# A change to a kernel

A Trainium2 kernel in raw Bass. Each change is traced through the code before it is run; then its result is given, and at the end why.

## The inputs

From the reference program:

~~~python
D_MODEL = 1024
BATCH = 1
SEQ = 512
DEPTH = 2
GRID_W = 64
CTX_LEN = 256
N_MIXERS = 2
N_FNET_LAYERS = (DEPTH + 1) // 2
N_RWKV_LAYERS = DEPTH // 2
N_VRES_LAYERS = N_RWKV_LAYERS - 1
FNET_GROUPS = 4
FNET_GROUP_DIM = D_MODEL // FNET_GROUPS
HEAD_SIZE = 64
N_HEADS = D_MODEL // HEAD_SIZE
D_DECAY_LORA = 64
D_AAA_LORA = 64
D_MV_LORA = 32
D_GATE_LORA = 128
N_DIRS = 2
N_EXPERTS = 16
D_EXPERT = 1024
CAPACITY_FACTOR = 2
NORM_EPS = 1e-6
LNX_EPS = 64e-5
HEAD_DIM = 64
N_GROUP_HEADS = 4
GROUP_WIDTH = N_GROUP_HEADS * HEAD_DIM
MIX_WIDTH = 4 * GROUP_WIDTH
MLA_Q_RANK = 256
MLA_KV_RANK = 128
MLA_NOPE = 64
MLA_ROPE = 32
MLA_V = 64
SWA_KV_HEADS = 2
SWA_WINDOW = 128
IDX_HEADS = 8
IDX_DIM = 32
DSA_TOPK = 256
FOX_HEADS = 4
D_FF = 4 * D_MODEL
ROPE_THETA = 10000.0
Q_BLOCK = 128
EPS = 1e-6
IN_WIDTH = sum(IN_SPLITS)
_drawn_inputs = setup_inputs
def setup_inputs(seed=0):
    out = dict(first_inputs(seed))
    for name, value in second_inputs(seed + 1).items():
        if name != "x":
            out[name + "_2"] = value
    return out
def setup_inputs(seed=0):
    import zlib
    import numpy as np
    out = dict(_drawn_inputs(seed))
    spreads = {}
    factors = {'ada_b': 3.033,
     'fnet_bo': 7.535,
     'rw_w1': 3.38,
     'rw_w2': 3.361,
     'rw_lnx_b': 8.0,
     'mla_q_norm_2': 8.0,
     'mla_kv_norm_2': 5.794,
     'swa_sinks_2': 8.0,
     'fox_b_f_2': 3.88}
    for name, (base, spread) in spreads.items():
        noise = np.random.default_rng([zlib.crc32(name.encode()), seed]).standard_normal(out[name].shape)
        drawn = base * np.exp(spread * noise) if base else spread * noise
        out[name] = __import__('jax').numpy.asarray(drawn.astype(out[name].dtype))
    for name, factor in factors.items():
        out[name] = (out[name] * factor).astype(out[name].dtype)
    return out
~~~

## The kernel

This version passes the check below. Parts that the changes do not touch are left out, as marked.

~~~python
import concourse.bass as bass
from concourse import mybir
from contextlib import ExitStack, contextmanager
import itertools
import math
import numpy as np
D = 1024
KT = D // 128
NX, NC = 512, 256
NE = 16
CAPX, CAPC = 2 * NX // NE, 2 * NC // NE
FILL = CAPX + CAPC
HALF = 512
RING = 3
ADA_SLABS, FNET_SLABS, EXPERT_SLABS, RWKV_SLABS, LAYER_SLABS = 12, 3, 6, 9, 24
# ... lines 16 to 20 left out
HEADS = 4
# ... lines 22 to 26 left out
_n = 0
# ... lines 28 to 33 left out
_n = 0
# ... lines 35 to 42 left out
_n = 0
# ... lines 44 to 48 left out
FN = {}
_n = 0
for _name, _w in [("C", 2 * 129), ("S", 2 * 128), ("cx", 2 * 257), ("cc", 129), ("sx", 2 * 255), ("sc", 127), ("alt", 386), ("w128", 1024)]:
    FN[_name] = (_n, _n + _w)
# ... lines 53 to 163 left out
AT_BANK, AT_FREE = {}, {}
# ... lines 165 to 180 left out
        self.order, self.last = order, 0
    def next(self, *name):
        at = place_in(self.order, name)
        n, self.last = at - self.last, at
        assert n > 0, name
        return n
    def one(self, *name):
        n = self.next(*name)
        assert n == 1, name
        return n
    def rest(self):
        n, self.last = len(self.order) - self.last, 0
# ... lines 193 to 197 left out
    def at(self, more=0):
# ... lines 199 to 211 left out
}
XS_BANK = {"xs0": 2, "xs1": 3, "xsc0": 0, "xsc1": 1}
# ... lines 214 to 222 stand in the diff
    True: {
        "g0x": (4, "dve", "ys0", 1), "g0c": (5, "dve", "ys0", 1), "u0x": (2, "dve", "sc1", 1), "u0c": (3, "dve", "sc1", 1),
# ... lines 225 to 244 left out
class Side:
# ... lines 246 to 250 left out
        self.first = False
    def add(self, name):
        self.t[name].n += 1
        return 1
# ... lines 255 to 270 left out
    def slot(self):
        name = self.source()
        return self.t[name].n % RING + (RING if name == "more" else 0)
    def landed(self):
        turn = self.t[self.source()]
        v = 16 * (turn.n // RING + 1)
        for i, per in turn.loops:
            v = i * (16 * per // RING) + v
        return v
    def next_slab(self):
        at = self.slot()
        self.t[self.source()].n += 1
        return (self.K.first_ring if self.first else self.K.ring)[at]
    @contextmanager
    def loop(self, name, turns):
        first = {k: t.n for k, t in self.t.items()}
# ... lines 287 to 297 left out
def build(nc, slabs_d, vecs_d, tabs1_d, tabs2_d, aux_d, lora_d, x_d, ctx_d, out_d, kv_d):
# ... lines 299 to 303 left out
    with stack:
        def sb(name, shape):
            return stack.enter_context(nc.sbuf_tensor(name, shape, f32))
        def sem(name):
            return stack.enter_context(nc.semaphore(name))
        ring = [sb(f"ring{s}", [128, KT, HALF]) for s in range(RING)]
        resx, resc = sb("resx", [128, KT, NX]), sb("resc", [128, KT, NC])
        hx, hc = sb("hx", [128, KT, NX]), sb("hc", [128, KT, NC])
        vecs, tabs1 = sb("vecs_sb", [128, NVEC]), sb("tabs1_sb", [128, NTAB1])
        mod = sb("mod", [128, 2, 6, KT, 2])
# ... lines 314 to 316 left out
        work = sb("work", [128, WORK])
        PB = stack.enter_context(nc.psum_tensor("bank", [128, 8, 512], f32))
        P = [PB[:, i, :] for i in range(8)]
        slab_loaded = [sem(f"slab_loaded{s}") for s in range(2 * RING)]
# ... lines 321 to 324 left out
        norm_dve, norm_act, norm_pe, norm_pool = (sem(n) for n in ("norm_dve", "norm_act", "norm_pe", "norm_pool"))
# ... lines 326 to 333 left out
        ad_pe, ad_dve, ad_act, x_loaded, context_loaded, waves_loaded = (sem(n) for n in ("ad_pe", "ad_dve", "ad_act", "x_loaded", "context_loaded", "waves_loaded"))
        rt_pe, rt_dve, rt_act, places_loaded = (sem(n) for n in ("rt_pe", "rt_dve", "rt_act", "places_loaded"))
        xs_filled, xs_drained, xs_drained_act = (sem(n) for n in ("xs_filled", "xs_drained", "xs_drained_act"))
        slab_used, filled, drained, fed, mix_used = (sem(n) for n in ("slab_used", "filled", "drained", "fed", "mix_used"))
        asked, answered, tables_loaded, aux_loaded, stored = (sem(n) for n in ("asked", "answered", "tables_loaded", "aux_loaded", "stored"))
# ... lines 339 to 341 left out
        def vec(name):
            return vecs[:, VEC[name][0]:VEC[name][1]]
# ... lines 344 to 353 left out
        def flat(t):
            return t[:, :, :].rearrange("p a b -> p (a b)")
        ident, ones, headones = tab("ident"), tab("ones"), tab("headones")
# ... lines 357 to 361 left out
        rwp = vec("rwp").rearrange("p (q j) -> p q j", q=KT + 1)
        router = vec("router").rearrange("p (l k e) -> p l k e", l=2, k=KT)
        layer2 = vec("layer2").rearrange("p (l j) -> p l j", l=2)
        segx = (resx, hx, NX, 0)
        segc = (resc, hc, NC, 1)
        sqx, sqc = cut(work, 0, KT, NX), cut(work, KT * NX, KT, NC)
        rstd = cut(work, KT * (NX + NC), NX + NC)
# ... lines 369 to 376 stand in the diff
        AO, o = cut(work, o, 3, 4 * 128), o + 12 * 128
# ... lines 378 to 381 left out
        w128, o = cut(work, o, D), o + D
        assert o <= 16384
        ux, uc = cut(work, 16384, KT, NX), cut(work, 16384 + KT * NX, KT, NC)
        wsum = [cut(work, 16384 + 4096 * q, 8, HALF) for q in range(2)]
        o = 16384 + 8192
        nyq, o = cut(work, o, KT, 2), o + 2 * KT
        ghalf, o = cut(work, o, KT, 2), o + 2 * KT
        ngate, o = cut(work, o, KT, 2), o + 2 * KT
# ... lines 390 to 399 left out
        slot, o = cut(work, o, 768), o + 768
# ... lines 401 to 412 left out
        index = stack.enter_context(nc.sbuf_tensor("index", [128, 2], mybir.dt.uint32))
# ... lines 414 to 418 left out
        token_places = flat(pickx)
        best, best_place = slot[0:48, 0:CAPX], slot[0:48, CAPX:2 * CAPX]
        places_x, gates_x, places_c, gates_c = (slot[:, 2 * CAPX + NE // 2 * q:2 * CAPX + NE // 2 * (q + 1)] for q in range(4))
        before = KT * (NX + NC) + NX + NC
        wide_router, before = cut(work, before, 2, KT, 32), before + 2 * KT * 32
        logit_shift, before = cut(work, before, 6, NE), before + 6 * NE
        less_shift, before = work[0:NE, before:before + 2], before + 2
        token_root, before = cut(work, before, 6), before + 6
        assert before <= 8192
        expert_strips = expert_rows
        sums_d = kv_d[1, 0:KT].rearrange("q p t -> (q p t)").rearrange("(n d) -> n d", d=D)
        all_rows_d = kv_d[:, :].rearrange("l q p t -> (l q p t)").rearrange("(n d) -> n d", d=D)
        sum_rows = htok[:, 2:6, :]
        assert o - 2 * D <= WORK - RING * KT * HALF
        xsTc = cut(left, 0, KT, 2 * CAPC)
        gactc, hidc = cut(expert_rows, 0, 2, HALF // 2), expert_rows[:, HALF:HALF + HALF // 2]
        hidTc, o = cut(work, o, KT, 2 * CAPC), o + KT * 2 * CAPC
        putc, o = cut(work, o, NC), o + NC
        ysc, o = cut(work, o, 2, HALF // 2), o + HALF
# ... lines 438 to 442 left out
        K.ring = ring + [cut(work, WORK - (RING - q) * KT * HALF, KT, HALF) for q in range(RING)]
# ... lines 444 to 529 left out
        S, o = cut(work, o, HEADS, NX), o + HEADS * NX
# ... lines 531 to 535 left out
        of, rows_b = o2, {}
# ... lines 537 to 567 left out
        spread, o = cut(tabs1, o, 256), o + 256
# ... lines 569 to 604 left out
        def ex_count(order, l, i, name, first=0):
# ... lines 606 to 616 left out
        def rt_done(engine, name):
            order, count = {"pe": (RT_PE, rt_pe), "dve": (RT_DVE, rt_dve), "act": (RT_ACT, rt_act)}[engine]
            return count, place_in(order, (name,))
# ... lines 620 to 650 left out
        def level_banks(kind, g):
            b = {"H": (0, 4), "HT": (2, 6), "last": (2, 0)}[kind][g]
# ... lines 653 to 656 left out
        FIRST_PRE = (P[6], P[7]), (P[4], P[5])
        lv_dve, lv_act, lv_pool = (sem(n) for n in ("lv_dve", "lv_act", "lv_pool"))
# ... lines 659 to 669 stand in the diff
                at = n % (2 * RING)
                sp.dma_start(K.ring[at].rearrange("p a b -> p (a b)") if at >= RING else flat(ring[at]), slabs_d[first]).then_inc(slab_loaded[at], 16)
            def load_first(n, first):
                at = (n - ADA_SLABS - FNET_SLABS) % (2 * RING)
                sp.dma_start(K.first_ring[at].rearrange("p a b -> p (a b)") if at > RING else flat(K.first_ring[at]), slabs_d[first]).then_inc(slab_loaded[at], 16)
            def single(first, last, apart):
                for n in range(first, last):
                    sp.wait_ge(slab_used, n + 1 - apart)
                    load(n + RING)
            def experts(l, first, apart):
                others = {1: ("act", "g0"), 3: ("dve", "hid0"), 5: ("act", "g1"), 7: ("dve", "hid1"), 10: ("dve", "ys0"), 11: ("dve", "ys1")}
                def pair(i, last=False):
                    by_pe = 0
                    for q in range(12):
# ... lines 684 to 689 left out
                        else:
                            by_pe += 1
                            sp.wait_ge(slab_used, i * 6 + (first - apart + by_pe))
# ... lines 693 to 697 left out
                pair(NE // 2 - 1, True)
            for n in range(RING):
                load(n)
            e0 = ADA_SLABS + FNET_SLABS + LATE_SLABS
            m0 = e0 + NE * EXPERT_SLABS
            r0 = m0 + LATEST_SLABS
            e1 = r0 + RWKV_SLABS
# ... lines 705 to 724 stand in the diff
            sp.wait_ge(*rt_done("dve", "rows"))
            sp.dma_start(token_places, tabs1_d[:, TAB1["places"][0]:TAB1["places"][1]]).then_inc(places_loaded, 16)
            for n in range(f0, e0):
                sp.wait_ge(slab_used, n + 1)
                if n == f0 + RING:
                    sp.wait_ge(gathered, 32)
                load_first(n + 2 * RING, n + 2 * RING)
# ... lines 732 to 760 left out
            sp.wait_ge(slab_used, r0 + 7 - 48)
# ... lines 762 to 771 left out
        def _(pe):
# ... lines 773 to 793 left out
            def kept_warm(b, n, width=512):
                for _ in range(n):
                    pe.matmul(b[:, 0:width], ident, tabs1[:, 0:width], start=True, stop=True)
# ... lines 797 to 807 left out
            def dense(segs, first=None, again=None):
                pe.wait_ge(slab_loaded[me.slot()], me.landed())
# ... lines 810 to 820 left out
                pe.drain().then_inc(slab_used, 1)
# ... lines 822 to 827 left out
            ad = Steps(AD_PE)
            pe.wait_ge(tables_loaded, 32)
            def ada_slab(n):
                pe.wait_ge(slab_loaded[me.slot()], me.landed())
                w = me.next_slab()
                q = n % 4
                for k in range(KT):
                    for g in range(4):
                        m = mm(P[7][32 * g:32 * g + 32, 128 * q:128 * q + 128], cs[:, k, :], w[:, k, 128 * g:128 * g + 128], k, KT)
                if q == 3:
                    m.then_inc(ad_pe, ad.one("summed", n // 4))
                pe.drain().then_inc(slab_used, 1)
            def ada_turned(g):
                pe.wait_ge(*ad_done("act", "copied", g))
                if g:
                    pe.wait_ge(*ad_done("dve", "mod", g - 1))
                for q in range(4):
                    m = pe.transpose(P[6][:, 128 * q:128 * q + 128], adarow[:, (4 * g + q) * 128:(4 * g + q + 1) * 128], ident)
                m.then_inc(ad_pe, ad.one("turned", g))
            def late_slab(n):
                pe.wait_ge(slab_loaded[me.slot()], me.landed())
                w = me.next_slab()
                bank, q = (P[4], n) if n < 4 else (P[5], n - 4) if n < 6 else (P[2], n - 6) if n < 10 else (P[4], n - 10)
# ... lines 851 to 855 left out
                pe.drain().then_inc(slab_used, 1)
# ... lines 857 to 867 left out
            m.then_inc(ad_pe, ad.one("sums"))
# ... lines 869 to 871 left out
            pe.wait_ge(fed, me.next("fed"))
# ... lines 873 to 885 stand in the diff
                        pe.wait_ge(drained, me.reused())
                    b = me.next_bank()
                    name, wide_ = ("S", 128) if part is AO else ("C", 129)
                    for q in range(2):
                        for k in range(2):
                            kt = 4 * pair + 2 * q + k
                            if i == 0:
                                shifted(kt)
                            if i == 4:
# ... lines 895 to 911 stand in the diff
                mm(b[0:n, 0:257], of(AN)[0:2, :], fn("alt")[0:2, 0:257], 0, 3)
# ... lines 913 to 916 left out
            for g in range(4):
                for part in range(2):
# ... lines 919 to 923 left out
                    else:
                        mm(b[:, 0:255], AO[:, 0, 128 * g:128 * g + 128], fn("sx", 0, 255), 0, 2)
                        mm(b[:, 0:255], AO[0:127, 1, 128 * g:128 * g + 128], fn("sx", 1, 255)[0:127, :], 1, 2)
# ... lines 927 to 942 stand in the diff
            def raw_logits(tiles):
                pe.wait_ge(norm_dve, me.t["nd"].at(max(tiles) + 1))
                for h, b, n, j in ((resx, P[4], NX, 0), (resc, P[5], NC, 1)):
                    for k in tiles:
                        s = 32 * (k % 4)
# ... lines 948 to 963 stand in the diff
                    b = me.next_bank()
                    n = 386 if part == 0 else 382
# ... lines 966 to 972 stand in the diff
            added_squares(1, [(sqx, P[6], NX), (sqc, P[7], NC)])
            raw_logits(range(4, KT)).then_inc(rt_pe, rt.one("raw"))
# ... lines 975 to 977 left out
            def first_routing():
# ... lines 979 to 994 left out
                m.then_inc(rt_pe, rt.one("root"))
                pe.wait_ge(*rt_done("dve", "rows"))
                for tt in range(6):
                    m = mm(P[5][:, tt * NE:(tt + 1) * NE], expert_strips[:, tt * 128:(tt + 1) * 128], tab("strips"), 0, 1)
                m.then_inc(rt_pe, rt.one("logits"))
                for j in range(4, 6):
                    token_rows(j)
                pe.wait_ge(*rt_done("dve", "soft"))
# ... lines 1003 to 1009 left out
                m.then_inc(rt_pe, rt.one("gates"))
# ... lines 1011 to 1015 left out
                pe.wait_ge(*rt_done("dve", "best"))
                def spread(b, at, rows, count, table, places):
# ... lines 1018 to 1022 left out
                spread(P[7], 0, of_x, CAPX, best_place, x_places)
                spread(P[7], 32, of_c, CAPC, best_place, c_places).then_inc(rt_pe, rt.one("index"))
                spread(P[6], 8, of_x, CAPX, best, x_places)
# ... lines 1026 to 1032 stand in the diff
                else:
                    second_routing()
# ... lines 1035 to 1073 left out
            def first_experts_or_second(l, ctx):
                me.doubled = True
                def slab():
                    pe.wait_ge(slab_loaded[me.slot()], me.landed())
# ... lines 1078 to 1090 left out
                def experts(i, by_dma=False):
                    def bank(name):
                        b, engine, step, before = EX_BANK["last" if ctx and not by_dma and name[0] == "s" else ctx][name]
# ... lines 1094 to 1180 left out
                    for half in range(2):
# ... lines 1182 to 1194 left out
                        if ctx:
                            ba, bb = bank(f"sc{half}a"), bank(f"sc{half}b")
                            for c in range(2):
                                for q, b in ((0, ba), (1, bb)):
                                    rows = slice(64 * q, 64 * q + 64)
# ... lines 1200 to 1256 left out
            def banks(p, *name, after=()):
# ... lines 1258 to 1260 left out
                for engine in ("dve", "act", "pool"):
                    order = {"dve": RK_DVE, "act": RK_ACT, "pool": RK_POOL}[engine]
                    last = max(((-step[1], place_in(order, step[2:])) for step in list(after) + freed if step[0] == engine), default=None)
# ... lines 1264 to 1529 left out
            with me.loop("layer", 2) as l:
# ... lines 1531 to 1746 left out
                for c in range(2):
# ... lines 1748 to 1754 left out
                    for j in range(4):
                        pe.wait_ge(slab_loaded[me.slot()], me.landed())
# ... lines 1757 to 1766 left out
        def _(act):
            me = Side(act, K)
            t = me.t
            def tile_square(k, segs, wait=True):
                if wait:
                    act.wait_ge(norm_dve, me.next("nd"))
                for res, sq in segs:
                    m = act.activation(sq[:, k, :], res[:, k, :], ACT.Square)
                m.then_inc(norm_act, me.add("na"))
            def tile_squares(segs, wait=True):
                for k in range(KT):
                    tile_square(k, segs, wait)
# ... lines 1779 to 1792 left out
            both = [(resx, sqx), (resc, sqc)]
            act.wait_ge(tables_loaded, 32)
            act.wait_ge(fed, 1)
            act.activation(cs[:, :, 0:2], vec("c").rearrange("p (k j) -> p k j", j=2), ACT.Silu)
            act.drain().then_inc(answered, me.add("answered"))
            act.preload_act_table_set("natural_log_exp_and_others")
            ad = Steps(AD_ACT)
            def ada_copied(g):
                act.wait_ge(*ad_done("pe", "summed", g))
                act.activation(adarow[:, 512 * g:512 * g + 512], P[7][:, :], ACT.Copy).then_inc(ad_act, ad.one("copied", g))
            act.wait_ge(x_loaded, 16)
            for k in range(4):
                for half in range(2):
                    tile_square(k + 4 * half, [(resx, sqx0)], wait=False)
            act.wait_ge(*ad_done("pe", "sums"))
            for at, b, n in ((0, P[4], NX), (NX, P[5], NC)):
                act.activation(rstd[:, at:at + n], b[:, 0:n], ACT.Ln, bias=tiny, scale=1.0 / D)
            act.drain()
            act.activation(rstd[:, :], rstd[:, :], ACT.Exp, scale=-0.5).then_inc(norm_act, me.add("na"))
            ada_copied(0)
            act.wait_ge(*ad_done("dve", "mod", 0))
            for k in range(KT):
                act.activation(hx[:, k, 0:256], hx[:, k, 0:256], ACT.Identity, bias=mod[:, 0, 0, k, 0:1], scale=ghalf[:, k, 0:1])
                act.activation(hx[:, k, 257:512], hx[:, k, 257:512], ACT.Copy, scale=ghalf[:, k, 0:1]).then_inc(norm_act, me.add("na"))
            me.t["nd"].n += KT
            ada_copied(1)
            act.wait_ge(asked, me.next("asked"))
            for k in range(KT):
# ... lines 1821 to 1828 stand in the diff
                act.activation(late[first // LATE_SLABS][:, first % LATE_SLABS:first % LATE_SLABS + n, :].rearrange("p a b -> p (a b)"), bank[:, 0:128 * n], ACT.Copy).then_inc(late_copied, 1)
            def first_routing():
                rt = Steps(RT_ACT)
                act.wait_ge(*rt_done("pe", "root"))
                act.activation(token_root, P[6][:, 0:6 * NE].rearrange("p (t e) -> p t e", e=NE)[:, :, 0], ACT.Copy)
                act.drain().then_inc(rt_act, rt.one("root"))
                def token_rows(j):
                    tt, half = divmod(j, 2)
                    act.wait_ge(tok_filled, j + 1)
                    act.activation(htok[:, tt, 512 * half:512 * half + 512], P[j % 4][:, :], ACT.Copy, scale=token_root[:, tt:tt + 1]).then_inc(tok_drained, 1)
                for j in range(3):
                    token_rows(j)
                act.wait_ge(*rt_done("dve", "less"))
                act.activation(aff, aff, ACT.Exp).then_inc(rt_act, rt.one("exp"))
# ... lines 1843 to 1858 left out
            def second_routing():
                l, tiles = 1, 4
                act.wait_ge(asked, me.next("asked"))
# ... lines 1862 to 1864 left out
                for j in range(2 * tiles):
                    tt, half = divmod(j, 2)
                    act.wait_ge(tok_filled, 12 * l + j + 1)
                    act.activation(htok[:, tt, 512 * half:512 * half + 512], P[1 + j % 4][:, :], ACT.Copy).then_inc(tok_drained, 1)
# ... lines 1869 to 1933 left out
            def copied(p, dst, src, *name, scale=1.0):
# ... lines 1935 to 1949 left out
            def key_factors(p, d):
                pair = p + 1 if d == 0 else p
# ... lines 1952 to 2114 left out
            with me.loop("layer", 2) as l:
# ... lines 2116 to 2120 left out
                def copied(dst, src, *name, scale=1.0):
# ... lines 2122 to 2221 left out
            for k in range(KT):
                act.wait_ge(norm_dve, me.next("nd"))
                act.dma_start(out_d[128 * k:128 * k + 128, :], hx[:, k, :]).then_inc(stored, 16)
            act.wait_ge(stored, 16 * KT)
        @block.vector
        def _(v):
# ... lines 2228 to 2231 left out
            def tt(out, a, b, op):
                v.tensor_tensor(out, a, b, op)
# ... lines 2234 to 2240 left out
            def bc(x, *shape):
                return x.to_broadcast(list(shape))
# ... lines 2243 to 2258 left out
            ad = Steps(AD_DVE)
            v.wait_ge(context_loaded, 16)
            tt(sqc0, resc[:, :, :], resc[:, :, :], ALU.mult)
            v.drain()
            v.tensor_tensor(sqc0[:, 0:4, :], sqc0[:, 0:4, :], sqc0[:, 4:8, :], ALU.add).then_inc(ad_dve, ad.one("context"))
            for k in range(4):
                v.wait_ge(norm_act, 2 * k + 2)
                v.tensor_tensor(sqx0[:, k, :], sqx0[:, k, :], sqx0[:, k + 4, :], ALU.add).then_inc(ad_dve, ad.one("added", k))
# ... lines 2267 to 2278 stand in the diff
                tt(mods[:, 16 * g:16 * g + 16, :], P[6][:, :].rearrange("p (q r) -> p q r", r=32)[:, :, 0:2],
                   bc(vec("ada_b")[:, 16 * g:16 * g + 16].unsqueeze(2), 128, 16, 2), ALU.add)
                v.drain()
            def gained(j):
                m = mod[:, 0, 3 * j + 1, :, :]
                return v.scalar_tensor_tensor(m, m, 1.0, bc(norm_g[:, 0, j, :].unsqueeze(2), 128, KT, 2), ALU.add, ALU.mult)
            modulation(0)
            gained(0)
# ... lines 2287 to 2293 stand in the diff
            tt(nyq, nyq, mod[:, 0, 0, :, :], ALU.add)
            for k in range(KT):
                v.tensor_scalar(hc[:, k, 0:128], hc[:, k, 0:128], ghalf[:, k, 1:2], mod[:, 0, 0, k, 1:2], ALU.mult, ALU.add)
                v.tensor_scalar(hc[:, k, 129:256], hc[:, k, 129:256], ghalf[:, k, 1:2], None, ALU.mult).then_inc(norm_dve, me.add("nd"))
            me.first_bank()
            me.width = 6
            for pair in range(2):
                for _, _, n, part, j in FN_TILES:
                    v.wait_ge(filled, me.next("filled"))
                    b = me.next_bank()
                    w = 256 if part is AO else 258
# ... lines 2305 to 2314 stand in the diff
            for g in range(4):
                for dst, n in ((FE, 386), (FO, 382)):
                    v.wait_ge(filled, me.next("filled"))
                    b = me.next_bank()
                    v.tensor_copy(dst[:, g, :], b[:, 0:n]).then_inc(drained, 1)
# ... lines 2320 to 2333 stand in the diff
            for f in range(KT):
                if f == 4:
                    v.wait_ge(*rt_done("pe", "spread"))
# ... lines 2337 to 2342 stand in the diff
                    for res, n, j, at in ((resx, NX, 0, 0), (resc, NC, 1, (257, 255)[part])):
                        half = n // 2
                        first, last = res[:, f, part:half + 1 - part], res[:, f, n - 1:half:-1]
                        near = b[:, at:at + half + 1 - 2 * part]
                        far = near[:, 1:half] if part == 0 else near
                        v.scalar_tensor_tensor(first, near, mod[:, 0, 2, f, j:j + 1], first, ALU.mult, ALU.add)
# ... lines 2349 to 2353 left out
            def first_routing():
                me.t["na"].n += KT + 1
                v.wait_ge(norm_act, me.t["na"].at())
                v.wait_ge(*rt_done("pe", "raw"))
                v.tensor_tensor(expert_strips[:, 0:NX], P[4][:, :], rstd[:, 0:NX], ALU.mult)
                v.tensor_tensor(expert_strips[:, NX:768], P[5][:, 0:NC], rstd[:, NX:768], ALU.mult).then_inc(rt_dve, rt.one("rows"))
                v.memset(left[0:48, 0:NX], -1.0)
                v.wait_ge(*rt_done("pe", "logits"))
# ... lines 2362 to 2365 left out
                v.tensor_tensor(aff, aff, bc(amax.unsqueeze(2), 128, 6, NE), ALU.subtract).then_inc(rt_dve, rt.one("less"))
                v.wait_ge(*rt_done("act", "exp"))
# ... lines 2368 to 2371 left out
                v.tensor_tensor(aff, aff, bc(amax.unsqueeze(2), 128, 6, NE), ALU.mult).then_inc(rt_dve, rt.one("soft"))
                v.wait_ge(*rt_done("pe", "gates"))
# ... lines 2374 to 2376 left out
                for n in range(CAPX // 8):
                    rows = slice(0, 48 if n < CAPC // 8 else NE)
# ... lines 2379 to 2385 left out
                v.tensor_copy(best_place[32:48, 0:CAPC], best_index[32:48, 0:CAPC]).then_inc(rt_dve, rt.one("best"))
                v.wait_ge(*rt_done("pe", "index"))
                v.tensor_copy(index_x[:, :], P[7][:, 0:8])
                v.tensor_scalar(index_c[:, :], P[7][0:2 * CAPC, 32:40], float(NX), None, ALU.add).then_inc(rt_dve, rt.one("index"))
# ... lines 2390 to 2394 left out
                v.tensor_copy(index_kept[:, :], P[6][0:CAPX, 16:16 + NE]).then_inc(rt_dve, rt.one("tables"))
# ... lines 2396 to 2509 left out
                            v.scalar_tensor_tensor(resx[:, f, :], P[EX_BANK["last" if ctx else False][f"sx{f}"][0]][:, :], mod[:, l, 5, f, 0:1], resx[:, f, :], ALU.mult, ALU.add).then_inc(ex_drained, 1)
# ... lines 2511 to 2603 left out
                v.tensor_tensor(by_halves(XT, g), level_banks("last", g),
                                bc(eye2.unsqueeze(1).unsqueeze(1), 128, 2, 3, CH), ALU.add).then_inc(lv_dve, 1)
# ... lines 2606 to 2678 left out
                v.tensor_tensor(Bc[d][:, cs_, :], p3, bc(ETd[d][:, cs_].unsqueeze(2), 128, GC, CH), ALU.mult).then_inc(rk_dve, rk.one("bc", d, b))
# ... lines 2680 to 2817 left out
            with me.loop("layer", 2) as l:
# ... lines 2819 to 2979 left out
                v.tensor_tensor(h_t["t4"], h_t["t2"], hx[:, 4:8, 0:256], ALU.subtract).then_inc(ff_turned, 1)
# ... lines 2981 to 3000 left out
                for c in range(2):
# ... lines 3002 to 3014 left out
                    for j in range(4):
                        near, far = slice(0, 256), slice(256, 512)
                        combined(12 * c + 8 + j, lambda: plus(resx[:, 2 * j, near], c11, resx[:, 2 * j, near]))
                        for k, half, part in ((2 * j, far, c12), (2 * j + 1, near, c21), (2 * j + 1, far, c22)):
                            m = plus(resx[:, k, half], part, resx[:, k, half])
                            if c and half == far:
# ... lines 3021 to 3023 left out
            scaled([(resx, hx, NX, 0)], rstd2, lambda k, j: vec("final2")[:, k:k + 1])
        @block.gpsimd
# ... lines 3026 to 3040 stand in the diff
                pool.wait_ge(slab_loaded[me.slot()], me.landed())
                w = me.next_slab()
# ... lines 3043 to 3051 stand in the diff
                        pool.drain()
# ... lines 3053 to 3059 left out
            def rows_in(i):
# ... lines 3061 to 3064 left out
                pool.indirect_dma_start(rowsx, None, rows_d, bass.IndirectOffsetOnAxis(index[:, 0:1], 0)).then_inc(gathered, 16)
                pool.indirect_dma_start(rowsc, None, rows_d, bass.IndirectOffsetOnAxis(index[0:2 * CAPC, 1:2], 0)).then_inc(gathered, 16)
            pool.wait_ge(*rt_done("dve", "index"))
# ... lines 3068 to 3071 left out
            pool.wait_ge(*rt_done("dve", "tables"))
            with pool.Fori(0, NE // 2 - 1) as i:
# ... lines 3074 to 3080 left out
                for e in range(2):
                    rows = slice(CAPX * e, CAPX * e + CAPX)
# ... lines 3083 to 3087 left out
            def late_biases(first, n, j):
                rows, m = mods[:, first:first + n, :], mod[:, 1, 3 * j + 1, :, :]
# ... lines 3090 to 3144 left out
            for p in range(KT):
                for d in range(2):
                    before = p - 1 if d == 0 else p
# ... lines 3148 to 3157 left out
            with me.loop("layer", 2) as l:
                me.t["slab"].n += 8
                def sums(a, s1, s2, s3, s4):
                    pool.tensor_tensor(s3, a["a11"], a["a21"], ALU.subtract).then_inc(ff_pool, 1)
                    pool.tensor_tensor(s1, a["a21"], a["a22"], ALU.add).then_inc(ff_pool, 1)
                    pool.drain()
                    pool.tensor_tensor(s2, s1, a["a11"], ALU.subtract).then_inc(ff_pool, 1)
                    pool.drain()
                    pool.tensor_tensor(s4, a["a12"], s2, ALU.subtract).then_inc(ff_pool, 1)
                def half_sums(a, half):
# ... lines 3168 to 3171 left out
                    a11, a12, a21, a22 = (a[name][:, cut_, :] for name in ("a11", "a12", "a21", "a22"))
# ... lines 3173 to 3214 left out
def shape_tables():
# ... lines 3216 to 3240 left out
        half = d // 2
# ... lines 3242 to 3259 left out
    first = np.zeros((128, 4096))
    def put(name, a, w):
        lo = FN[name][0]
        for j, at in enumerate(range(0, a.shape[0], 128)):
# ... lines 3264 to 3269 left out
    for name, T, at in (("x", 512, 0), ("c", 256, 257)):
        half = T // 2
# ... lines 3272 to 3277 left out
def lay_out(i):
# ... lines 3279 to 3283 left out
    def add(w):
        nonlocal n
        k, cols = w.shape
        for c in range(0, cols, 512):
            part = w[:, c:c + 512]
            slabs[n].reshape(128, 8, 512)[:, 0:k // 128, 0:part.shape[1]] = part.reshape(k // 128, 128, -1).transpose(1, 0, 2)
            n += 1
    def moe(l):
        nonlocal n
        for e in range(0, NE, 2):
# ... lines 3294 to 3302 left out
                halves("moe_wu", h)
            first = n
# ... lines 3305 to 3319 stand in the diff
    add(np.concatenate([g["rw_w1"][0, 0], g["rw_w1"][0, 1], g["rw_a1"][0, 1], g["rw_a1"][0, 0], g["rw_g1"][0]], 1))
    for w in ("rw_wk", "rw_wv", "rw_wr"):
# ... lines 3322 to 3359 left out
    def rows(v):
# ... lines 3361 to 3389 left out
~~~

## The check

Each version is built for the chip and then run in the instruction-level simulator with its race detector on. The run must end, and the outputs must be finite and agree with the reference within bounds. A version can fail by a data race, a semaphore race, a deadlock, NaN or inf, wrong values, a read of memory that it has not written, or a refusal by the build. The simulator fills memory that was never written with NaN and refuses most reads of bytes that still belong to an earlier tile. The race detector takes semaphore waits and drains, with what follows from them, as order. Queue order serves between TensorE's matmuls and transposes, except in the row-tile case below; on another engine it does not order a compute instruction's write after an earlier compute instruction's read, whatever the distance. It also counts as data races, when nothing orders them, two engines on one PSUM bank and 32-partition quadrant, reads included; two matmuls from different row tiles of one tiling mode into one bank and quadrant; and two Pool instructions in which different Q7 cores both read or both write the same 16 partitions, the cores being counted from each operand's start partition. A wait on an engine's compute instruction covers its earlier compute instructions. Most reads of SBUF or PSUM bytes last written under another tensor's name are refused, padding included.

## Change 1, to the kernel above

~~~diff
--- before.py
+++ after.py
@@ -214,9 +214,9 @@
 AD_PE = [("sums",)] + [(_n, _g) for _g in range(3) for _n in ("summed", "turned")]
 AD_DVE = [("context",)] + [("added", _k) for _k in range(4)] + [("folded",)] + [("mod", _g) for _g in range(3)]
 AD_ACT = [("copied", _g) for _g in range(3)]
-FRONT = ["a0", "a1", "a2", "a3", "a4", "a5", "w0", "w1", "a6", "a7", "a8", "a9", "tables", "a10", "a11"]
+FRONT = ["a0", "a1", "a2", "a3", "w0", "w1", "a4", "a5", "a6", "a7", "a8", "a9", "a10", "a11", "tables"]
 RT_PE = [(_n,) for _n in ("shift", "spread", "raw", "root", "logits", "gates", "index", "tables")]
-RT_DVE = [(_n,) for _n in ("shift", "router", "spread", "rows", "less", "soft", "best", "index", "tables")]
+RT_DVE = [(_n,) for _n in ("shift", "spread", "router", "rows", "less", "soft", "best", "index", "tables")]
 RT_ACT = [(_n,) for _n in ("root", "exp")]
 EX_ACT = ["g0", "g1", "T0", "T1"]
 EX_BANK = {
@@ -369,8 +369,8 @@
         sqx0, sqc0 = cut(work, 8192, KT, NX), cut(work, 8192 + KT * NX, KT, NC)
         sqx3 = cut(work, 8192, KT, NX)
         gate_bias = cut(work, WORK - 2 * KT, KT, 2)
-        waves = work[:, 0:FN["S"][1]]
-        adarow = work[:, 1024:1024 + ADA_SLABS * 128]
+        tables = work[:, 0:KT * HALF]
+        adarow = work[:, KT * HALF:KT * HALF + ADA_SLABS * 128]
         cs = cut(work, WORK - 2 * KT - KT * 32, KT, 32)
         o = 8192
         AE, o = cut(work, o, 3, 4 * 129), o + 12 * 129
@@ -659,11 +659,13 @@
         block = stack.enter_context(nc.Block())
         @block.sync
         def _(sp):
+            sp.dma_start(resx[:, :, :], x_d.rearrange("(k p) t -> p k t", p=128)).then_inc(x_loaded, 16)
             sp.dma_start(vecs[:, :], vecs_d).then_inc(tables_loaded, 16)
+            sp.dma_start(resc[:, :, :], ctx_d.rearrange("(k p) t -> p k t", p=128)).then_inc(context_loaded, 16)
             sp.dma_start(tabs1[:, :], tabs1_d[:, 0:NTAB1]).then_inc(tables_loaded, 16)
-            sp.dma_start(resx[:, :, :], x_d.rearrange("(k p) t -> p k t", p=128)).then_inc(x_loaded, 16)
-            sp.dma_start(resc[:, :, :], ctx_d.rearrange("(k p) t -> p k t", p=128)).then_inc(context_loaded, 16)
-            sp.dma_start(waves, slabs_d[FRONT.index("tables")][:, 0:FN["S"][1]]).then_inc(waves_loaded, 16)
+            def load_tables(first, last):
+                sp.dma_start(tables[:, first:last], slabs_d[FRONT.index("tables")][:, first:last]).then_inc(waves_loaded, 16)
+            load_tables(0, FN["S"][1])
             def load(n, first=None):
                 sp.dma_start(flat(ring[n % RING]), slabs_d[n] if first is None else slabs_d[first]).then_inc(slab_loaded[n % RING], 16)
             def load_six(n, first):
@@ -705,20 +707,27 @@
             l0 = e1 + NE * EXPERT_SLABS
             f0 = ADA_SLABS + FNET_SLABS
             used = 0
-            for n in range(f0 - RING):
-                if FRONT[n] in ("w0", "w1"):
-                    sp.wait_ge(norm_pool, 2 + int(FRONT[n][1]))
+            for n in range(RING, f0):
+                before = FRONT[n - RING]
+                if before in ("w0", "w1"):
+                    sp.wait_ge(norm_pool, 1 + int(before[1]))
                 else:
                     used += 1
                     sp.wait_ge(slab_used, used)
-                load(n + RING)
+                if FRONT[n] == "tables":
+                    sp.dma_start(ring[n % RING][:, 0, 0:4], slabs_d[n][:, 0:4]).then_inc(slab_loaded[n % RING], 16)
+                else:
+                    load(n)
+                if FRONT[n] == "a3":
+                    load_tables(FN["S"][1], FN["w128"][1])
             sp.wait_ge(*rt_done("pe", "shift"))
             load_first(f0 + RING, f0 + RING)
-            sp.wait_ge(norm_pool, 4)
-            for n in range(f0 - RING, f0):
+            for n in range(f0, f0 + RING - 1):
                 used += 1
                 sp.wait_ge(slab_used, used)
-                load(n + RING)
+                load(n)
+            sp.wait_ge(slab_loaded[RING - 1], 16 * (f0 // RING))
+            load(f0 + RING - 1)
             sp.wait_ge(*rt_done("pe", "raw"))
             load_first(f0 + RING + 1, f0 + RING + 1)
             load_first(f0 + RING + 2, f0 + RING + 2)
@@ -873,13 +882,13 @@
             for n in range(4):
                 ada_slab(n)
             ada_turned(0)
+            kept_warm(P[0], 4)
             me.first_bank()
             me.width = 6
             pe.wait_ge(waves_loaded, 16)
             def fn(name, a=None, n=None):
                 lo, hi = FN[name]
-                whole = waves if name in "CS" else tables
-                return whole[:, lo:hi] if a is None else whole[:, lo + a * n:lo + (a + 1) * n]
+                return tables[:, lo:hi] if a is None else tables[:, lo + a * n:lo + (a + 1) * n]
             for pair in range(2):
                 for i, (src, at, n, part, _) in enumerate(FN_TILES):
                     if me.reuses():
@@ -895,17 +904,8 @@
                                 scaled(kt)
                             m = mm(b[0:n, wide_ * q:wide_ * (q + 1)], src[:, kt, at:at + n], fn(name, k, wide_), k, 2)
                     m.then_inc(filled, me.add("filled"))
-                for n in (4, 5) if pair == 0 else ():
-                    ada_slab(n)
-            me.t["slab"].n += 2
-            ada_slab(6)
-            ada_slab(7)
             pe.wait_ge(fed, me.next("fed"))
-            ada_turned(1)
-            ada_slab(8)
-            ada_slab(9)
-            pe.wait_ge(slab_loaded[me.slot()], me.landed())
-            tables = flat(me.next_slab())
+            pe.wait_ge(waves_loaded, 32)
             pe.wait_ge(drained, me.first_bank())
             def even(b, of):
                 n = 128 if of(AE[:, 0, :]).free_size() == 128 else 4
@@ -927,16 +927,15 @@
                         mm(b[:, 255:382], AO[0:127, 2, 128 * g:128 * g + 128], fn("sc")[0:127, :], 0, 1).then_inc(filled, me.add("filled"))
             pe.wait_ge(drained, me.reused())
             even(me.next_bank(), lambda a: a.rearrange("p (g f) -> p g f", g=4)[:, :, 128])
-            pe.drain().then_inc(slab_used, 1)
-            ada_slab(10)
-            ada_slab(11)
+            for n in range(4, 8):
+                ada_slab(n)
+            ada_turned(1)
             rt = Steps(RT_PE)
             pe.wait_ge(drained, me.t["filled"].at(-3))
             pe.wait_ge(*ad_done("dve", "mod", 1))
             for k in range(KT):
                 m = mm(P[5][0:NE, 0:2], router[:, 0, k, :], mod[:, 0, 3, k, :], k, KT)
             m.then_inc(rt_pe, rt.one("shift"))
-            ada_turned(2)
             pe.wait_ge(fed, me.next("fed"))
             pe.wait_ge(drained, me.first_bank())
             me.width = 4
@@ -948,16 +947,20 @@
                         m = pe.matmul(b[s:s + 32, 0:n], wide_router[:, j, k, :], h[:, k, :], start=(k < 4), stop=(k >= 4))
                 return m
             for f in range(KT):
+                if f < 4:
+                    ada_slab(8 + f)
+                if f == 5:
+                    ada_turned(2)
                 if f == 2:
                     pe.wait_ge(*rt_done("dve", "shift"))
                     for j in range(2):
                         m = mm(P[5][:, 16 + NE * j:16 + NE * j + NE], less_shift[:, j:j + 1].to_broadcast([NE, 128]), ident[0:NE, 0:NE], 0, 1)
                     m.then_inc(rt_pe, rt.one("spread"))
                 if f == 6:
-                    pe.wait_ge(*rt_done("dve", "spread"))
+                    pe.wait_ge(*rt_done("dve", "router"))
                     raw_logits(range(4))
                 if f % 4 == 0:
-                    pe.wait_ge(norm_pool, 4)
+                    pe.wait_ge(norm_pool, 3)
                 for part in range(2):
                     if me.reuses():
                         pe.wait_ge(drained, me.reused())
@@ -966,7 +969,8 @@
                     for g in range(4):
                         m = mm(b[:, 0:n], wsum[part][:, 4 * (f // 4) + g, 128 * (f % 4):128 * (f % 4) + 128], (FE, FO)[part][:, g, :], g, 5 - part)
                         if f == 4 and part == 1 and g == 0:
-                            m.then_inc(slab_used, 2)
+                            me.t["slab"].n += 1
+                            m.then_inc(slab_used, 3)
                     if part == 0:
                         m = mm(b[:, 0:n], w128[0:4, 128 * f:128 * f + 128], FM[0:4, :], 4, 5)
                     m.then_inc(filled, me.add("filled"))
@@ -1026,7 +1030,7 @@
                 spread(P[6], 40, of_c, CAPC, best, c_places)
                 mm(P[6][0:CAPX, 16:16 + NE], best_place[of_x, :], ident[of_x, of_x], 0, 1).then_inc(rt_pe, rt.one("tables"))
                 pe.wait_ge(tok_drained, 12)
-                kept_warm(P[1], 4)
+                kept_warm(P[1], 8)
             def moe(l, ctx):
                 if ctx:
                     first_routing()
@@ -1821,8 +1825,10 @@
                 act.activation(resx[:, k, :], resx[:, k, :], ACT.Identity, bias=gate_bias[:, k, 0:1])
                 act.activation(resc[:, k, :], resc[:, k, :], ACT.Identity, bias=gate_bias[:, k, 1:2])
             act.drain().then_inc(answered, me.add("answered"))
-            ada_copied(2)
-            tile_squares(both)
+            for k in range(KT):
+                if k == 3:
+                    ada_copied(2)
+                tile_square(k, both)
             root(rstd, [(P[6], NX), (P[7], NC)])
             def late_copy(bank, first, n, summed):
                 act.wait_ge(late_summed, summed)
@@ -2267,12 +2273,17 @@
             v.wait_ge(norm_act, KT + 1)
             tt(ux, resx[:, :, :], bc(rstd[:, 0:NX].unsqueeze(1), 128, KT, NX), ALU.mult)
             v.drain()
-            half = NX // 2
-            near, far = ux[:, :, 1:half], ux[:, :, NX - 1:half:-1]
-            tt(hx[:, :, 1:half], near, far, ALU.add)
-            tt(hx[:, :, half + 1:NX], near, far, ALU.subtract)
-            tt(hx[:, :, 0:1], ux[:, :, 0:1], ux[:, :, 0:1], ALU.add)
-            v.tensor_tensor(nyq[:, :, 0:1], ux[:, :, half:half + 1], ux[:, :, half:half + 1], ALU.add).then_inc(ad_dve, ad.one("folded"))
+            tt(uc, resc[:, :, :], bc(rstd[:, NX:NX + NC].unsqueeze(1), 128, KT, NC), ALU.mult)
+            for u, h, n, j in ((ux, hx, NX, 0), (uc, hc, NC, 1)):
+                if j:
+                    v.drain()
+                half = n // 2
+                near, far = u[:, :, 1:half], u[:, :, n - 1:half:-1]
+                tt(h[:, :, 1:half], near, far, ALU.add)
+                tt(h[:, :, half + 1:n], near, far, ALU.subtract)
+                tt(h[:, :, 0:1], u[:, :, 0:1], u[:, :, 0:1], ALU.add)
+                m = v.tensor_tensor(nyq[:, :, j:j + 1], u[:, :, half:half + 1], u[:, :, half:half + 1], ALU.add)
+            m.then_inc(ad_dve, ad.one("folded"))
             def modulation(g):
                 v.wait_ge(*ad_done("pe", "turned", g))
                 v.wait_ge(tables_loaded, 32)
@@ -2287,7 +2298,6 @@
             v.drain()
             v.tensor_scalar(ghalf, mod[:, 0, 1, :, :], 0.5, None, ALU.mult).then_inc(ad_dve, ad.one("mod", 0))
             v.drain()
-            v.wait_ge(norm_pool, 1)
             me.t["na"].n += 1 + 2 * KT
             tt(nyq, nyq, ghalf, ALU.mult)
             v.drain()
@@ -2305,10 +2315,6 @@
                     dst = part[0:n, w * pair:w * pair + w] if j is None else part[0:n, j, w * pair:w * pair + w]
                     v.tensor_copy(dst, b[0:n, 0:w]).then_inc(drained, 1)
             v.drain().then_inc(fed, me.add("fed"))
-            modulation(1)
-            tt(gate_bias, bc(vec("fnet_bo").unsqueeze(2), 128, KT, 2), mod[:, 0, 2, :, :], ALU.mult)
-            v.tensor_scalar(ngate, mod[:, 0, 2, :, :], -1.0, None, ALU.mult).then_inc(ad_dve, ad.one("mod", 1))
-            v.drain().then_inc(asked, me.add("asked"))
             rt = Steps(RT_DVE)
             v.memset(wide_router[:, :, :, :], 0.0)
             me.first_bank()
@@ -2320,14 +2326,12 @@
             v.wait_ge(filled, me.next("filled"))
             v.tensor_copy(FM[0:4, :], me.next_bank()[0:4, 0:386]).then_inc(drained, 1)
             v.drain().then_inc(fed, me.add("fed"))
+            modulation(1)
+            tt(gate_bias, bc(vec("fnet_bo").unsqueeze(2), 128, KT, 2), mod[:, 0, 2, :, :], ALU.mult)
+            v.tensor_scalar(ngate, mod[:, 0, 2, :, :], -1.0, None, ALU.mult).then_inc(ad_dve, ad.one("mod", 1))
+            v.drain().then_inc(asked, me.add("asked"))
             v.wait_ge(*rt_done("pe", "shift"))
             v.tensor_copy(less_shift, P[5][0:NE, 0:2]).then_inc(rt_dve, rt.one("shift"))
-            modulation(2)
-            gained(1).then_inc(ad_dve, ad.one("mod", 2))
-            v.drain()
-            for j in range(2):
-                m = v.tensor_tensor(wide_router[:, j, :, 0:NE], router[:, 0, :, :], bc(mod[:, 0, 4, :, j:j + 1], 128, KT, NE), ALU.mult)
-            m.then_inc(rt_dve, rt.one("router"))
             me.first_bank()
             me.width = 4
             v.wait_ge(answered, me.next("answered"))
@@ -2337,6 +2341,13 @@
                     for j, lo, hi in ((0, 0, 4), (1, 4, 6)):
                         m = v.tensor_copy(logit_shift[:, lo:hi, :], bc(P[5][:, 16 + NE * j:16 + NE * j + NE].unsqueeze(1), 128, hi - lo, NE))
                     m.then_inc(rt_dve, rt.one("spread"))
+                if f == 5:
+                    modulation(2)
+                    gained(1).then_inc(ad_dve, ad.one("mod", 2))
+                    v.drain()
+                    for j in range(2):
+                        m = v.tensor_tensor(wide_router[:, j, :, 0:NE], router[:, 0, :, :], bc(mod[:, 0, 4, :, j:j + 1], 128, KT, NE), ALU.mult)
+                    m.then_inc(rt_dve, rt.one("router"))
                 for part in range(2):
                     v.wait_ge(filled, me.next("filled"))
                     b = me.next_bank()
@@ -3026,15 +3037,6 @@
         def _(pool):
             me = Side(pool, K)
             pool.wait_ge(norm_act, KT + 1)
-            pool.tensor_tensor(uc, resc[:, :, :], rstd[:, NX:NX + NC].unsqueeze(1).to_broadcast([128, KT, NC]), ALU.mult)
-            pool.drain()
-            half = NC // 2
-            near, far = uc[:, :, 1:half], uc[:, :, NC - 1:half:-1]
-            pool.tensor_tensor(hc[:, :, 1:half], near, far, ALU.add)
-            pool.tensor_tensor(hc[:, :, half + 1:NC], near, far, ALU.subtract)
-            pool.tensor_tensor(hc[:, :, 0:1], uc[:, :, 0:1], uc[:, :, 0:1], ALU.add)
-            pool.tensor_tensor(nyq[:, :, 1:2], uc[:, :, half:half + 1], uc[:, :, half:half + 1], ALU.add).then_inc(norm_pool, 1)
-            pool.drain()
             pool.wait_ge(*ad_done("dve", "folded"))
             me.t["slab"].n = FRONT.index("w0")
             for half in range(2):
@@ -3043,9 +3045,8 @@
                 pool.tensor_tensor(wsum[0][:, 4 * half:4 * half + 4, :], w[:, 0:4, :], w[:, 4:8, :], ALU.add)
                 pool.tensor_tensor(wsum[1][:, 4 * half:4 * half + 4, :], w[:, 0:4, :], w[:, 4:8, :], ALU.subtract)
                 pool.drain().then_inc(norm_pool, 1)
-            me.t["slab"].n = FRONT.index("tables")
-            pool.wait_ge(slab_loaded[me.slot()], me.landed())
-            pool.tensor_copy(w128[0:4, :], flat(me.next_slab())[0:4, FN["w128"][0]:FN["w128"][1]]).then_inc(norm_pool, 1)
+            pool.wait_ge(waves_loaded, 32)
+            pool.tensor_copy(w128[0:4, :], tables[0:4, FN["w128"][0]:FN["w128"][1]]).then_inc(norm_pool, 1)
             def squares_summed(tiles, parts):
                 for k in tiles:
                     if k > 1:
@@ -3305,15 +3306,14 @@
             halves("moe_wd", 0)
             halves("moe_wd", 1)
             slabs[[first + 1, first + 2]] = slabs[[first + 2, first + 1]]
-    add(g["ada_w"][0][:, 0:6 * HALF])
+    add(g["ada_w"][0][:, 0:4 * HALF])
     wo = g["fnet_wo"][0].reshape(4, 256, D)
     far = np.concatenate([np.zeros((4, 1, D), f), wo[:, 255:128:-1]], 1)
     add(np.concatenate([wo[:, 0:128].reshape(512, D), far.reshape(512, D)], 0))
-    add(g["ada_w"][0][:, 6 * HALF:10 * HALF])
+    add(g["ada_w"][0][:, 4 * HALF:])
     slabs[n] = fnet
     slabs[n][0:4, FN["w128"][0]:FN["w128"][1]] = wo[:, 128]
     n += 1
-    add(g["ada_w"][0][:, 10 * HALF:])
     add(g["ada_w"][1][:, 0:LATE_SLABS * HALF])
     moe(0)
     add(g["ada_w"][1][:, LATE_SLABS * HALF:])
~~~

### Trace

1. Hunks in order.
 - FRONT moves w0/w1 to indices 4 and 5 and "tables" to 14. RT_DVE swaps "spread" and "router".
 - `tables` becomes work columns 0:4096, `adarow` 4096:5632.
 - SP reorders the first loads, splits the table load in two on `waves_loaded`, and rewrites the slab loop for n = 3..14 with new `norm_pool` thresholds; the last slab is gated by `slab_loaded[2]`.
 - PE: `fn` uses `tables`; `ada_slab` 4–7 come after the transforms and 8–11 inside the f loop; the `slab` skip of 2 goes; a skip of 1 and `slab_used` +3 come at f == 4; `ada_turned(2)` moves to f == 5; more warming matmuls.
 - ACT: `ada_copied(2)` goes between the squares of tiles 2 and 3.
 - DVE takes over the context fold; `modulation(1)` and `modulation(2)` move later.
 - Pool loses the fold and copies w128 from `tables`.
 - Host slabs are reordered to match FRONT.

2. Host against FRONT. `add` of columns 0:4*HALF gives a0..a3, then the two wo slabs give w0 and w1, columns 4*HALF onward give a4..a11, then `slabs[n] = fnet`. That is indices 0–3, 4–5, 6–13 and 14, which agrees with FRONT.

3. SP slots, n % 3.
 - Slot 0 gets a0 (n=0), a3 (3), a4 (6), a7 (9), a10 (12).
 - Slot 1 gets a1 (1), w0 (4), a5 (7), a8 (10), a11 (13).
 - Slot 2 gets a2 (2), w1 (5), a6 (8), a9 (11), tables (14).
 - Waits: n=3,4,5,6 need `slab_used` 1,2,3,4. n=7 has before = "w0" and needs `norm_pool` >= 1; n=8 needs `norm_pool` >= 2; n=9 needs `slab_used` 5.

4. Does Pool use the right slots? `me.t["slab"].n = FRONT.index("w0")` is 4: slot 1, landed 16*(4//3+1) = 32. Next is 5: slot 2, 32. These are the w0 and w1 loads. Its two drains give `norm_pool` 1 and 2, and the w128 copy gives 3, matching PE's new `norm_pool` wait of 3. The removed fold increment accounts for the lower numbers.

5. PE's own slab count. `for n in range(4): ada_slab(n)` takes counts 0..3, which are a0..a3. In the old order a4 and a5 were counts 4 and 5, `me.t["slab"].n += 2` stepped over w0 and w1, a6..a9 took 8..11, the tables slab 12, and a10 and a11 took 13 and 14. That totals 15 = f0 with no hidden step.
 The new text deletes that `+= 2`. The only replacement is `me.t["slab"].n += 1` at f == 4. After the four slabs and the transforms, `for n in range(4, 8): ada_slab(n)` therefore starts at count 4, whereas a4 is load 6. The left-out lines are unchanged and the old total leaves no room for a skip in them.

6. First trip, `ada_slab(4)`: `me.slot()` = 4 % 3 = 1, `me.landed()` = 32. PE waits `slab_loaded[1]` >= 32, which w0's landing meets, and reads ring[1] through `w[:, k, 128 * g:128 * g + 128]`. SP loads a5 into ring[1] after only `sp.wait_ge(norm_pool, 1 + int(before[1]))`, that is `norm_pool` >= 1.
 Could some other wait order the a5 DMA against this PE read? The a5 load takes `slab_loaded[1]` to 48, which PE does not wait for here; `fed` and `waves_loaded` 32 do not follow a5's landing. In the other direction, SP's latest `slab_used` wait before a5 is 4, from a3. Neither side waits on the other. PE reads ring[1] while a DMA write to the same bytes is unordered with it.

7. Second trip, `ada_slab(5)`: count 5, slot 2, landed 32, which is w1. a6 (n=8) writes ring[2] after `norm_pool` >= 2. The same unordered pair occurs.
 Third trip, `ada_slab(6)`: count 6, slot 0, landed 48, which is a4. SP's n=9 writes a7 to ring[0] on `slab_used` 5, which the drain of the mistaken `ada_slab(4)` posts; nothing there says a4 has been read, or has even landed. The Trainium skill's DMA page states that two DMAs through the same engine are not ordered and that ordering comes from the completion semaphore; the a4 and a7 writes lack it here, so their increments on `slab_loaded[0]` could also mix.
 Last trip, `ada_slab(11)`: count 11, slot 2, landed 64, which is a9. The count ends at 12, then 13 after the skip, where the late slabs start at 15.

8. If the race were ignored, the values would be wrong too: a4's columns of the modulation would be computed from w0 or a5. That comes behind the race. Is the wait of 32 itself a semaphore race? a5's issue follows Pool's wait on w0's landing, so the order of increments 32 then 48 on slot 1 is fixed; no mixing arises at this first point.

9. Remaining places: `adarow` against `sqc`. `sqc[:, k, :]` starts at 4096 + 256k; `adarow` group 2 is 5120:5632, which is sqc tiles 4 and 5. `ada_copied(2)` precedes tile 3 on ACT. PE reads group 2 in `ada_turned(2)` at f == 5. ACT's tile 4 waits on the fifth `norm_dve` count after the first KT, whereas DVE's wait on "turned" 2 sits in `modulation(2)` at f == 5. If the left-out DVE lines signal each tile at its end, tile 4's square is unordered with that transpose: a second possible race. Those signal lines are left out, so this is not the deciding point.

10. Groups 0 and 1 of `adarow` are 4096:5120, overlaid by sqc tiles 0–3. PE's reads precede DVE's `modulation(1)`, which precedes every residual update, so these are ordered.
 `wsum` overlays `ux` and `uc`; Pool waits `ad_done("dve", "folded")`, and "folded" now rides on the context part's last instruction, after both folds. That wait closes it.
 `nyq` is now written wholly by DVE, with a drain before its later use.

11. Could the kernel hang before step 6? SP reaches a5 with `slab_used` 4 and `norm_pool` 1; PE reaches `ada_slab(4)` with `fed`, `waves_loaded` 32 (the second table load is issued at n=3) and the drained counts. No cycle is seen before that point.

12. Forecast: PE's slab counter lags by two after a3, so `ada_slab(4)` reads ring[1] behind a wait for 32 while the a5 DMA into ring[1] is unordered with it. This holds on every schedule and comes before the wrong values reach an output, so a data race should be reported first.

Verdict before the run: it fails with a data race (chance of passing: 3 in 100).

### Result

The version failed with a data race.

~~~text
RaceCondition: Single-core race (core 0)
READ(ring1) without proper synchronization with prior op WRITE(ring1) that updates slab_loaded1 to 48, but this READ only waited on slab_loaded1 >= 32. The prior op is SDMA packets on HWDGE queue of SP (qSPDynamicHW) engines 0,1,2,3,4,5,6,7,8,9,10,11,12,13,14,15 (#13 on engine 0).
Prior Instruction I-70 :  SP DMACopy wait:S[norm_pool]>=1 out=[dt.float32@ring1_set:[[4096, 128], [1, 4096]]] in=[dt.float32@slabs_set+3670016:[[4096, 128], [1, 4096]]] queue=qSPDynamicHW mode=Copy oob_is_err=True cce_op=AluOpType.bypass single_packet=False ant_dge_precooked=True  update:S[slab_loaded1]+=16
Current Instruction I-890 :  PE Matmult wait:S[slab_loaded1]>=32 out=[dt.float32@bank_set+3584:[[4096, 32], [1, 128]]] in=[dt.float32@ring1_set:[[4096, 128], [1, 128]], dt.float32@work_set+25072:[[25344, 128], [1, 32]]] start_tensor_calc=True stop_tensor_calc=False tile_size=(128, 32) tile_position=(0, 0) 
~~~

## Trying a fix

Steps 5 and 6 found it: I-890 is `ada_slab(4)` reading `ring1` at `slab_loaded1` >= 32; I-70 is a5's load, raising it to 48. Restoring the skip of two before slab 4 realigns PE. Step 9's `adarow` overlap also gets a wait on ACT.

~~~diff
--- before.py
+++ after.py
@@ -928,4 +928,5 @@
             pe.wait_ge(drained, me.reused())
             even(me.next_bank(), lambda a: a.rearrange("p (g f) -> p g f", g=4)[:, :, 128])
+            me.t["slab"].n += 2
             for n in range(4, 8):
                 ada_slab(n)
@@ -1829,4 +1830,6 @@
                 if k == 3:
                     ada_copied(2)
+                if k == 4:
+                    act.wait_ge(*ad_done("pe", "turned", 2))
                 tile_square(k, both)
             root(rstd, [(P[6], NX), (P[7], NC)])
~~~

PE now takes loads 6 to 13 for a4 to a11, and the later skip brings it to 15. The transposes of group 2 finish before ACT overwrites columns 5120:5376; they need only ACT's earlier copy, so no cycle arises. The main risk is a second fault in left-out lines that rely on `norm_pool` or Pool's slab count, both lower than before. Chance of passing: 77 in 100.

The patched version passed the check.

The pass confirms the restored skip: a4 to a11 are read behind their own landings. This cures the fault and keeps the change; the patched version was not run on a chip. Whether the ACT wait is needed rests on left-out `norm_dve` signals; it holds tile 4's square until group 2's transposes are done. Those do not "need only ACT's earlier copy": `ada_turned(2)` also waits for DVE's "mod" 1, without a cycle.

## Why change 1 failed

The rule: a read must be ordered after the full landing of the load that it reads, and a later load into the same slot must be ordered after that read. The Trainium skill's DMA page gives the full completion count as the sign that data has landed. Before the change, the deleted `me.t["slab"].n += 2` kept PE's slot and `landed()` on its own load. A chip would be harmed too: PE would multiply w0 or a5 in place of a4 (not run).

The trace in hindsight. The forecast was right, and steps 5 and 6 decided it. The results do not test step 7's later trips, step 8's wrong values or step 9's second race in the failing version: the run stopped before them. Step 9 rests on left-out DVE signal lines, as it said. The patched version orders that overlap with a wait on ACT, so its pass does not show whether the race was real.

To carry over. When a change reorders a slab stream that several engines consume through private counters, recount each engine's counter, skips included, and match each computed slot and landing value to the slab loaded there.
